# Two attention layers, each followed by a product-key expert block

A Trainium2 kernel in raw Bass, and a series of changes to it. Each change is traced through the code, then its result is given.

Weights stream from HBM through the four slots of `raw`; ScalarE copies each half unit into `whi`, VectorE puts the remainder in `wlo`, and TensorE multiplies both, ordered by `landed`, `hi_done`, `lo_done` and `consumed`. In the first expert phase TensorE, ScalarE and VectorE walk 128 key groups: VectorE sums each PSUM result into one of two `ssum` buffers and ScalarE applies GELU. The first `WHOLE` = 62 results go to rows of `act`; the later rows start as 1.0 from a GpSimd memset and are multiplied by their GELU result in `scale`. From group `MID` = 64 on, VectorE builds one-hot matrices `w1` and `w2` for four tokens, TensorE multiplies them into a PSUM bank, and `merge` multiplies those four token columns of all 128 rows of `act` by that gate. The semaphores `hots_ready`, `gated`, `merged`, `scaled`, `gelu_done` and `blank` order these steps.

## The inputs

The reference program's inputs, by name, type and shape:

~~~text
x: float32 [1, 256, 2048]
rel_bias: float32 [32, 32]
a_norm: float32 [1, 2048]
a_w_qkv: float32 [1, 2048, 6144]
a_q_norm: float32 [1, 64]
a_k_norm: float32 [1, 64]
a_lambda: float32 [1, 4, 64]
a_subln: float32 [1, 128]
a_w_o: float32 [1, 2048, 2048]
kv_norm: float32 [2048]
kv_w: float32 [2048, 512]
kv_k_norm: float32 [64]
b_norm: float32 [1, 2048]
b_w_q: float32 [1, 2048, 2048]
b_q_norm: float32 [1, 64]
b_sinks: float32 [1, 32]
b_w_o: float32 [1, 2048, 2048]
ffn_norm: float32 [2, 2048]
peer_w_query: float32 [2, 2048, 2048]
peer_sub_keys: float32 [2, 2, 128, 128]
peer_u: float32 [2, 16384, 2048]
peer_v: float32 [2, 16384, 2048]
~~~

## The kernel

This version passes the check below. Parts that the changes do not touch are left out, as marked.

~~~python
import math
from contextlib import ExitStack
import numpy as np
import concourse.bass as bass
from concourse import mybir
F32 = mybir.dt.float32
F32R = mybir.dt.float32r
U32 = mybir.dt.uint32
ALU = mybir.AluOpType
ACT = mybir.ActivationFunctionType
AX = mybir.AxisListType
P = 128
D = 2048
T = 256
TT = T // P
KC = D // P
QKV = 3 * D
NB = 512
UNIT = 1024
HALF = UNIT // 2
SPLITS = 4
SLOTS = 4
HEADS = 16
MAPS = 2 * HEADS
HD = 64
KVH = 4
GROUP = MAPS // KVH
CHUNK = 64
BUCKETS = 32
MAX_DIST = 128
RELS = 2 * T - 1
NKEYS = 128
PH = 8
TOPK = 16
EPS = 1e-6
LAM_INIT = 0.8 - 0.6 * math.exp(0.0)
LOWEST = -3.0e38
MASKED = -1.0e30
GT = 4
MERGES = T // GT
MID = NKEYS - MERGES
WHOLE = MID - 2
PHASES = [("qkv", QKV // NB, 8), ("o0", D // NB, 8), ("pq0", KC, 2), ("u0", NKEYS, 2), ("v0", NKEYS, 2),
# ... lines 44 to 49 left out
GROUPS = {name: n for name, n, _ in PHASES}
UNITS = {name: n * k for name, n, k in PHASES}
def build(nc, d):
    ctx = ExitStack()
    with ctx:
        def sb(name, shape, dt=F32, c=ctx):
            return c.enter_context(nc.sbuf_tensor(name, shape, dt))
        def sem(name):
            return ctx.enter_context(nc.semaphore(name))
# ... lines 59 to 104 left out
        with ExitStack() as c:
# ... lines 106 to 110 left out
            with ExitStack() as c2:
                sc = sb("sc", [P, TT, 2 * PH, NKEYS], c=c2)
                sb("sc_pad", [P, 4 * T], c=c2)
                sc2 = sb("sc2", [P, TT, 2 * PH, NKEYS], c=c2)
                cand = sb("cand", [P, TT, PH, TOPK * TOPK], c=c2)
                pqT = sb("pqT", [P, 2 * PH, T], c=c2)
# ... lines 117 to 124 left out
        with ExitStack() as c:
            act = sb("act", [P, NKEYS, T], c=c)
        ps = ctx.enter_context(nc.psum_tensor("ps", [P, 8, NB], F32))
        landed = [sem(f"landed{k}") for k in range(SLOTS)]
# ... lines 129 to 144 left out
        diffs_ready, eg_ready, sel_ready, sel_turned = map(sem, ("diffs_ready", "eg_ready", "sel_ready", "sel_turned"))
        gelu_done, scaled, blank = sem("gelu_done"), sem("scaled"), sem("blank")
        hots_ready, gated, merged = sem("hots_ready"), sem("gated"), sem("merged")
        ahi_ready, alo_ready = sem("ahi_ready"), sem("alo_ready")
        dve_step = sem("dve_step")
        stored = sem("stored")
        N_CONST = 21
        def groups(eng, name, body):
            n = GROUPS[name]
            if n <= 4:
                for g in range(n):
                    body(g, g)
                return
            body(0, 0)
            body(1, 1)
            with eng.Fori(1, n // 2) as i:
                body(i * 2, 0)
                body(i * 2 + 1, 1)
        def pairs(eng, g0, g1, body):
            with eng.Fori(g0 // 2, g1 // 2) as i:
                body(i * 2, 0)
                body(i * 2 + 1, 1)
        def load_units(sp, name):
            src = d[name]
            def load(n, k, wait):
                if wait:
                    sp.wait_ge(lo_done, n * 2 + 2 * (UNIT0[name] - SLOTS + 1))
                sp.dma_start(raw[:, k, :], src[n]).then_inc(landed[k], 16)
            for k in range(SLOTS):
                load(k, k, UNIT0[name] > 0)
            with sp.Fori(1, UNITS[name] // SLOTS) as i:
                for k in range(SLOTS):
                    load(i * SLOTS + k, k, True)
        def is_first(name, half):
            return name == "qkv" and isinstance(half, int) and half < SPLITS
        def split_hi(a, name, half, x):
            h0, k, y = 2 * UNIT0[name], x // 2, x % 2
            if y == 0:
                a.wait_ge(landed[k], (half - x) * (16 // (2 * SLOTS)) + (h0 * 16 // (2 * SLOTS) + 16))
            if not is_first(name, half):
                a.wait_ge(consumed, half + (h0 - SPLITS + 1))
            nc.scalar.activation(whi[:, x % SPLITS, :], raw[:, k, y * HALF:(y + 1) * HALF], ACT.Copy).then_inc(hi_done, 1)
        def split_lo(v, name, half, x):
            h0, k, y = 2 * UNIT0[name], x // 2, x % 2
            v.wait_ge(hi_done, half + (h0 + 1))
            if not is_first(name, half):
                v.wait_ge(consumed, half + (h0 - SPLITS + 1))
            nc.vector.tensor_tensor(wlo[:, x % SPLITS, :], raw[:, k, y * HALF:(y + 1) * HALF],
                                    whi[:, x % SPLITS, :].bitcast(F32), ALU.subtract).then_inc(lo_done, 1)
        def start_hi(a, name):
            for x in range(SPLITS):
                split_hi(a, name, x, x)
        def start_lo(v, name):
            for x in range(SPLITS):
                split_lo(v, name, x, x)
        def started(g, x):
            return isinstance(g, int) and g == 0 and x < SPLITS
        def slot_of(name, k):
            return (GROUP0[name] + k) % 2
        def project_pe(pe, name, n_turned):
            def body(g, k):
                if not (name == "qkv" and isinstance(g, int) and g < 2):
                    pe.wait_ge(evac, g + (GROUP0[name] - 1))
                slot = slot_of(name, k)
                for c in range(KC):
                    if isinstance(g, int) and g == 0:
                        pe.wait_ge(ht_lo, KC * (n_turned - 1) + c + 1)
                    pe.wait_ge(lo_done, g * KC + (2 * UNIT0[name] + c + 1))
                    w_hi, w_lo = whi[:, c % SPLITS, :], wlo[:, c % SPLITS, :]
                    for tt in range(TT):
                        out = ps[:, 2 * slot + tt, :]
                        x_hi, x_lo = hT[:, c, 0, tt * P:(tt + 1) * P], hT[:, c, 1, tt * P:(tt + 1) * P]
                        nc.tensor.matmul(out, x_hi, w_hi, start=(c == 0), stop=False)
                        nc.tensor.matmul(out, x_hi, w_lo, start=False, stop=False)
                        last = nc.tensor.matmul(out, x_lo, w_hi, start=False, stop=(c == KC - 1))
                    last.then_inc(consumed, 1)
            groups(pe, name, body)
        def project_act(a, name):
            def body(g, k):
                for x in range(KC):
                    if not started(g, x):
                        split_hi(a, name, g * KC + x, x % (2 * SLOTS))
            groups(a, name, body)
        def project_dve(v, name, take_out):
            def take(g, k):
                v.wait_ge(consumed, g * KC + (2 * UNIT0[name] + KC))
                for tt in range(TT):
                    last = take_out(g, tt, ps[:, 2 * slot_of(name, k) + tt, :])
                last.then_inc(evac, 1)
            def body(g, k):
                for x in range(KC):
                    if x == SPLITS and not (isinstance(g, int) and g == 0):
                        take(g - 1, k - 1)
                    if not started(g, x):
                        split_lo(v, name, g * KC + x, x % (2 * SLOTS))
            groups(v, name, body)
            take(GROUPS[name] - 1, GROUPS[name] - 1)
        QUART = HALF // P
        GH = KC // QUART
        def columns_pe(pe, name, n_turned, in_groups=groups):
            def body(g, k):
                pe.wait_ge(evac, g + (GROUP0[name] - 1))
                bank = 2 * slot_of(name, k)
                for x in range(GH):
                    if isinstance(g, int) and g == 0:
                        pe.wait_ge(ht_lo, KC * (n_turned - 1) + QUART * (x + 1))
                    pe.wait_ge(lo_done, g * GH + (2 * UNIT0[name] + x + 1))
                    for y in range(QUART):
                        c = QUART * x + y
                        nc.tensor.matmul(ps[:, bank, :], whi[:, x, y * P:(y + 1) * P],
                                         hT[:, c, :, :].rearrange("p s t -> p (s t)"), start=(c == 0), stop=False)
                        last = nc.tensor.matmul(ps[:, bank, 0:T], wlo[:, x, y * P:(y + 1) * P], hT[:, c, 0, :],
                                                start=False, stop=(c == KC - 1))
                    last.then_inc(consumed, 1)
            in_groups(pe, name, body)
        def columns_act(a, name):
            def body(g, k):
                for x in range(GH):
                    if not started(g, x):
                        split_hi(a, name, g * GH + x, GH * (k % 2) + x)
            groups(a, name, body)
        def take_columns(v, name, g, k, take_out):
            v.wait_ge(consumed, g * GH + (2 * UNIT0[name] + GH))
            take_out(g, k, ps[:, 2 * slot_of(name, k), :].rearrange("p (s t) -> p t s", s=2))
        def columns_dve(v, name, take_out):
            def body(g, k):
                for x in range(GH):
                    if not started(g, x):
                        split_lo(v, name, g * GH + x, GH * (k % 2) + x)
                if not (isinstance(g, int) and g == 0):
                    take_columns(v, name, g - 1, (k - 1) % 2, take_out)
            groups(v, name, body)
            take_columns(v, name, GROUPS[name] - 1, 1, take_out)
        def rows_norm_act(a, r):
            for tt in range(TT):
                nc.scalar.activation(xn[:, tt, :], h[:, tt, :], ACT.Square, accum_out=gss[:, tt, 0:1]).then_inc(sq_ready, 1)
            root_act(a, r, 1)
        def root_act(a, r, width):
            a.wait_ge(ms_ready, r + 1)
            nc.scalar.activation(gss[:, :, 0:width], gss[:, :, 0:width], ACT.Sqrt).then_inc(root_ready, 1)
        def roots_dve(v, link, r, width, n):
            nc.vector.tensor_scalar(gss[:, :, 0:width], gss[:, :, 0:width], 1.0 / n, EPS, ALU.mult,
                                    ALU.add).then_inc(ms_ready, 1)
            v.wait_ge(root_ready, r + 1)
            link(nc.vector.reciprocal(grs[:, :, 0:width], gss[:, :, 0:width]))
        def rows_norm_dve(v, link, r):
            v.wait_ge(sq_ready, 2 * (r + 1))
            roots_dve(v, link, r, 1, D)
            for tt in range(TT):
                last = nc.vector.tensor_scalar(xn[:, tt, :], h[:, tt, :], grs[:, tt, 0:1], None, ALU.mult)
            last.then_inc(xn_ready, 1)
        def heads_norm_act(a, r, n_used, src, squares):
            for tt in range(TT):
                if n_used + tt:
                    a.wait_ge(sq_used, 2 * n_used + tt)
                nc.scalar.activation(squares, src(tt), ACT.Square).then_inc(sq_ready, 1)
        def heads_norm_dve(v, link, r, src, squares, n_heads, width, write):
            for tt in range(TT):
                v.wait_ge(sq_ready, 2 * r + tt + 1)
                last = nc.vector.tensor_reduce(gss[:, tt, 0:n_heads], squares.rearrange("p (g e) -> p g e", e=width),
                                               AX.X, ALU.add)
                last.then_inc(sq_used, 1)
            v.wait_ge(sq_used, 2 * (1 + [1, 2, 5, 6].index(r)))
            roots_dve(v, link, r, n_heads, width)
            for tt in range(TT):
                last = write(tt, grs[:, tt, 0:n_heads].unsqueeze(2).to_broadcast([P, n_heads, width]))
            last.then_inc(xn_ready, 1)
        def turn_pe(pe, s, n_xn):
            pe.wait_ge(xn_ready, n_xn)
            for c in range(KC):
                if c >= 4 or s > 0:
                    pe.wait_ge(ht_lo, KC * s + max(c - 3, 0))
                for tt in range(TT):
                    last = nc.tensor.transpose(ps[:, 4 + c % 4, tt * P:(tt + 1) * P], xn[:, tt, c * P:(c + 1) * P], ident[:, :])
                last.then_inc(turned, 1)
        def turn_act(a, s, gain):
            for c in range(KC):
                a.wait_ge(turned, KC * s + c + 1)
                nc.scalar.activation(hT[:, c, 0, :], ps[:, 4 + c % 4, 0:T], ACT.Copy, scale=gain(c)).then_inc(ht_hi, 1)
        def turn_dve(v, s, gain):
            for c in range(KC):
                v.wait_ge(ht_hi, KC * s + c + 1)
                nc.vector.scalar_tensor_tensor(out=hT[:, c, 1, :], in0=ps[:, 4 + c % 4, 0:T], scalar=gain(c),
                                               in1=hT[:, c, 0, :].bitcast(F32), op0=ALU.mult,
                                               op1=ALU.subtract).then_inc(ht_lo, 1)
        KB = (HEADS, KVH)
        COPIED = (0, HEADS // 2 + HEADS)
        def keys_at(b):
            if b < HEADS // 2:
                return kbd[:, b, :, :]
            b -= HEADS // 2
            return qkv[:, b // 4, (b % 4) * 2 * T:(b % 4 + 1) * 2 * T].rearrange("p (m t) -> p m t", m=2)
        ZEROED = (2 + 2 * TT, 4 + 2 * TT)
        def zero_keys_pool(g, layer):
            g.wait_ge(consumed, 2 * UNIT0["o0" if layer == 0 else "o1"])
            g.wait_ge(bias_ready, layer + 1)
            n = min(HEADS // 2, KB[layer])
            done = 0 if layer == 0 else ZEROED[0]
            nc.gpsimd.memset(kbd[0:HD, 0:n, 1, :], 0.0).then_inc(zeroed, 1)
            g.wait_ge(zeroed, done + 1)
# ... lines 345 to 354 left out
        def turn_qk_pe(pe, layer, n_xn):
            pe.wait_ge(xn_ready, n_xn)
            for n in range(HEADS + KB[layer]):
                if n >= 4:
                    b = n - 4
                    if b >= HEADS or b % 2 == 0:
                        pe.wait_ge(qk_act, COPIED[layer] + (b // 2 + 1 if b < HEADS else b - HEADS // 2 + 1))
                    if b >= HEADS or b % 2 == 1:
                        pe.wait_ge(qk_dve, COPIED[layer] + (b // 2 + 1 if b < HEADS else b - HEADS // 2 + 1))
                col = n * P
                for tt in range(TT):
                    last = nc.tensor.transpose(ps[:, 4 + n % 4, tt * P:(tt + 1) * P], qkv[:, tt, col:col + P], ident[:, :])
                last.then_inc(qk_turned, 1)
        def turn_qk_copy(eng, layer, on_act):
            base = 0 if layer == 0 else 2 * HEADS
            for b in range(0 if on_act else 1, HEADS, 2):
                eng.wait_ge(qk_turned, base + b + 1)
                src = ps[:, 4 + b % 4, 0:T]
                if on_act:
                    nc.scalar.activation(qT[:, b, :], src, ACT.Copy, scale=gqk[:, layer:layer + 1]).then_inc(qk_act, 1)
                else:
                    nc.vector.tensor_scalar(qT[:, b, :], src, gqk[:, layer:layer + 1], None, ALU.mult).then_inc(qk_dve, 1)
            for b in range(KB[layer]):
                eng.wait_ge(qk_turned, base + HEADS + b + 1)
# ... lines 379 to 383 left out
        TILES = [(hp, qt) for hp in range(HEADS) for qt in range(TT)]
        def turned_probs(layer, n):
            if layer == 0:
                return pt_sb[:, n % 2, :]
            return qkv[:, n % 2, 9 * NB:10 * NB]
        def attend_pe(pe, layer):
# ... lines 390 to 393 left out
            def scores(n):
                hp, qt = TILES[n]
                keys = P * (qt + 1)
                kb = hp if layer == 0 else 2 * hp // GROUP
                if n0 + n >= 3:
                    pe.wait_ge(s_min, n0 + n - 2)
                out = ps[:, n % 3, :].rearrange("p (m t) -> p m t", m=2)[:, :, 0:keys]
                nc.tensor.matmul(out, qT[:, hp, qt * P:(qt + 1) * P], keys_at(kb)[:, :, 0:keys],
                                 start=True, stop=True).then_inc(scored, 1)
            def turn(n):
                hp, qt = TILES[n]
                if layer == 0:
                    pe.wait_ge(a_ready, n + 1)
                else:
                    pe.wait_ge(p_ready, n0 + n + 1)
                if n0 + n >= 2:
                    pe.wait_ge(pt_ready, n0 + n - 1)
                for m in range(layer + 1):
                    for kt in range(qt + 1):
# ... lines 413 to 416 left out
            def weigh(n):
                hp, qt = TILES[n]
                width = P if layer == 0 else HD
                col = 2 * D + hp * P if layer == 0 else 2 * D + (2 * hp // GROUP) * HD
                pe.wait_ge(pt_ready, n0 + n + 1)
                if n0 + n >= 2:
                    pe.wait_ge(o_done, n0 + n - 1)
                for m in range(layer + 1):
                    for kt in range(qt + 1):
# ... lines 426 to 437 left out
        def attend_act(a, layer):
            n0 = len(TILES) * layer
            def probs(n):
                hp, qt = TILES[n]
                keys = P * (qt + 1)
                a.wait_ge(s_min, n0 + n + 1)
                for m in range(2):
                    if layer == 1:
                        nc.scalar.activation(esink[:, n % 3, m:m + 1], sink[:, 2 * hp + m:2 * hp + m + 1], ACT.Exp,
                                             bias=nmx[:, n % 3, m:m + 1])
                    s = s_sb[:, n % 3, m * T:m * T + keys]
                    last = nc.scalar.activation(s, s, ACT.Exp, bias=nmx[:, n % 3, m:m + 1], scale=-1.0,
                                                accum_out=den[:, n % 3, m:m + 1])
                last.then_inc(p_ready, 1)
            def copy(n):
                hp, qt = TILES[n]
                a.wait_ge(p_turned, n0 + n + 1)
                if n0 + n >= 2:
                    a.wait_ge(pv_done, n0 + n - 1)
                w = (layer + 1) * P * (qt + 1)
                nc.scalar.copy(turned_probs(layer, n)[:, 0:w], ps[:, 3 + n % 2, 0:w]).then_inc(pt_ready, 1)
# ... lines 459 to 463 left out
        def attend_dve(v, layer, link):
            n0 = len(TILES) * layer
            v.wait_ge(bias_ready, layer + 1)
            def least(n):
                hp, qt = TILES[n]
                keys = P * (qt + 1)
                b0 = 0 if qt == 0 else P
                v.wait_ge(scored, n0 + n + 1)
                if n0 + n >= 3:
                    v.wait_ge(p_turned, n0 + n - 2)
                for m in range(2):
                    start = -LOWEST if layer == 0 else nsink[:, 2 * hp + m:2 * hp + m + 1]
# ... lines 476 to 480 left out
            def combine(n):
                hp, qt = TILES[n]
                keys = P * (qt + 1)
                par = n % 3
                v.wait_ge(p_ready, n0 + n + 1)
                if layer == 1:
                    link(nc.vector.tensor_tensor(den[:, par, :], den[:, par, :], esink[:, par, :], ALU.add))
# ... lines 488 to 494 left out
            def out(n):
                hp, qt = TILES[n]
                v.wait_ge(pv_done, n0 + n + 1)
                o = ps[:, 5 + n % 2, :]
                if layer == 0:
                    last = nc.vector.tensor_copy(xn[:, qt, hp * P:(hp + 1) * P], o[:, 0:P])
                else:
                    for m in range(2):
                        last = nc.vector.tensor_scalar(xn[:, qt, (2 * hp + m) * HD:(2 * hp + m + 1) * HD],
                                                       o[:, m * P:m * P + HD], rden[:, n % 3, m:m + 1], None, ALU.mult)
                last.then_inc(o_done, 1)
# ... lines 506 to 512 left out
        def sub_scores_pe(pe, layer):
            pe.wait_ge(evac, GROUP0[f"pq{layer}"] + KC)
            pe.wait_ge(subk_in, 16 * (layer + 1))
            for q in range(8):
                tt, hp0 = q // 4, 4 * (q % 4)
                if q >= 4:
                    pe.wait_ge(sc_copied, 8 * layer + q - 3)
                for x in range(4):
                    last = nc.tensor.matmul(ps[:, 4 + q % 4, x * P:(x + 1) * P], pqT[:, hp0 + x, tt * P:(tt + 1) * P],
                                            subk[:, (hp0 + x) % 2, :], start=True, stop=True)
                last.then_inc(psc_done, 1)
        def sub_scores_act(a, layer):
            for q in range(8):
                tt, hp0 = q // 4, 4 * (q % 4)
                a.wait_ge(psc_done, 8 * layer + q + 1)
                nc.scalar.copy(sc[:, tt, hp0:hp0 + 4, :].rearrange("p a b -> p (a b)"), ps[:, 4 + q % 4, :]).then_inc(sc_copied, 1)
        ROWS = TT * 2 * PH
        CANDS = TT * PH
        STEPS = 3 * TT * 2 * 2
        LOOKUP = ROWS + 1 + CANDS + 1
        SELECTING = LOOKUP + STEPS // 2
        GATES = LOOKUP + 4
        def top16_part(mark, x, vals, idx, src, spare):
            if x == 0:
                mark(nc.vector.max(vals[:, 0:8], src))
            elif x == 1:
                nc.vector.max_index(idx[:, 0:8], vals[:, 0:8], src)
                mark(nc.vector.match_replace(spare, vals[:, 0:8], src, LOWEST))
            elif x == 2:
                mark(nc.vector.max(vals[:, 8:16], spare))
            else:
                mark(nc.vector.max_index(idx[:, 8:16], vals[:, 8:16], spare))
        def select_part(v, layer, mark, marked, g, x):
            v.wait_ge(dve_step, marked())
            if g == 0 and x == 0:
                v.wait_ge(sc_copied, 8 * (layer + 1))
# ... lines 549 to 567 left out
            if g == 0:
                jflat = jf[:, :, :, :].rearrange("p t h k -> p t (h k)")
                if x == 0:
                    nc.vector.tensor_scalar(ja[:, 0, :, :], jflat, 4, None, ALU.logical_shift_right)
                    mark(nc.vector.tensor_scalar(ja[:, 1, :, :], jflat, TOPK - 1, None, ALU.bitwise_and))
                elif x == 1:
                    mark(nc.vector.tensor_copy(itf[:, :, :, :], it[:, :, :, :]))
                elif x == 2:
                    mark(nc.vector.tensor_copy(jaf[:, :, :, :], ja[:, :, :, :]))
                else:
                    sfr = sf[:, :, :, :].rearrange("p t h k -> p (t h) k")
                    nc.vector.tensor_tensor(gate, sfr, sfr[:, :, 0:1].to_broadcast([P, TT * PH, TOPK]), ALU.subtract).then_inc(diffs_ready, 1)
                return
            g -= 1
            if x % 2 == 0:
# ... lines 583 to 588 left out
                if step == 0:
                    mark(nc.vector.tensor_tensor(eq[:, :, :], iota[:, 0:TOPK].unsqueeze(1).to_broadcast([P, n, TOPK]),
                                                 jaf[:, half, tt, hh * n:(hh + 1) * n].unsqueeze(2).to_broadcast([P, n, TOPK]),
                                                 ALU.is_equal))
                elif step == 1:
                    mark(nc.vector.tensor_tensor(eq4, eq4, top.unsqueeze(2).to_broadcast([P, PH // 2, TOPK, TOPK]), ALU.mult))
                else:
                    last = nc.vector.tensor_reduce(sel[:, half, tt, hh * n:(hh + 1) * n], eq[:, :, :], AX.X, ALU.add)
                    if (tt, half, hh) == (TT - 1, 1, 1):
                        last.then_inc(sel_ready, 1)
                    else:
                        mark(last)
            elif x == 1:
                part = LOOKUP + g - GATES - 1
                if part == 0:
                    v.wait_ge(eg_ready, layer + 1)
                    mark(nc.vector.tensor_reduce(ssel[:, :], gate, AX.X, ALU.add))
                elif part == 1:
                    mark(nc.vector.reciprocal(rsel[:, :], ssel[:, :]))
                elif part == 2:
                    mark(nc.vector.tensor_tensor(gate, gate, rsel[:, :].unsqueeze(2).to_broadcast([P, TT * PH, TOPK]), ALU.mult))
        gate = sel[:, 2, :, :].rearrange("p t (h k) -> p (t h) k", k=TOPK)
        def experts_in_pe(pe, layer, n_turned):
            m0 = MERGES * layer
            def merge(g, k):
                b = g - MID
                pe.wait_ge(hots_ready, g + (m0 - MID + 1))
                if not (isinstance(g, int) and b < 2):
                    pe.wait_ge(merged, g + (m0 - MID - 1))
                for x in range(GT):
                    last = nc.tensor.matmul(ps[:, 4 + k, x * P:(x + 1) * P], w1[:, x, :], w2[:, x, :], start=True, stop=True)
                last.then_inc(gated, 1)
            def in_groups(pe, name, body):
# ... lines 622 to 628 left out
                last.then_inc(sel_turned, 1)
                for g in range(SELECTING, MID + 2):
                    body(g, g % 2)
                    if g >= MID:
                        merge(g, g % 2)
                def both(g, k):
                    body(g, k)
                    merge(g, k)
                pairs(pe, MID + 2, NKEYS, both)
            columns_pe(pe, f"u{layer}", n_turned, in_groups)
        def experts_in_act(a, layer):
            name = f"u{layer}"
            a.wait_ge(h_saved, 16 * (layer + 1))
            warm_up = lambda: nc.scalar.activation(warm[:, :], ones[:, :], ACT.Gelu_apprx_tanh)
            def gelu(g, k, to):
                a.wait_ge(evac, g + (GROUP0[name] + 1))
                nc.scalar.activation(to, ssum[:, k, :], ACT.Gelu_apprx_tanh).then_inc(gelu_done, 1)
            def body(g, k, whole=False):
                for x in range(GH):
                    if not started(g, x):
                        split_hi(a, name, g * GH + x, GH * k + x)
                    if x == 1 and not (isinstance(g, int) and g < 2):
                        gelu(g - 2, k, ssum[:, k, :] if whole else act[:, g - 2, :])
            body(0, 0)
            body(1, 1)
            warm_up()
            pairs(a, 2, GATES, body)
            a.wait_ge(diffs_ready, layer + 1)
            nc.scalar.activation(sel[:, 2, :, :], sel[:, 2, :, :], ACT.Exp).then_inc(eg_ready, 1)
            warm_up()
            pairs(a, GATES, WHOLE + 2, body)
            pairs(a, WHOLE + 2, NKEYS, lambda g, k: body(g, k, whole=True))
            gelu(NKEYS - 2, 0, ssum[:, 0, :])
            start_hi(a, f"v{layer}")
            gelu(NKEYS - 1, 1, ssum[:, 1, :])
        def experts_in_dve(v, layer, mark, marked):
            name = f"u{layer}"
            n0, m0, s0 = NKEYS * layer, MERGES * layer, (NKEYS - WHOLE) * layer
            def take(g, k, both):
                if not (isinstance(g, int) and g < 2):
                    if isinstance(g, int) and g < WHOLE + 2:
                        v.wait_ge(gelu_done, g + (n0 - 1))
                    else:
                        v.wait_ge(scaled, g + (s0 - WHOLE - 1))
                nc.vector.tensor_reduce(ssum[:, k, :], both, AX.X, ALU.add).then_inc(evac, 1)
            def hots(g, first):
                t0 = (g - MID) * GT
                if first:
                    for x in range(GT):
                        nc.vector.tensor_scalar(w1[:, x, :], iota[:, :], idxT[:, 0, bass.ds(t0 + x, 1)],
                                                idxT[:, 2, bass.ds(t0 + x, 1)], ALU.is_equal, ALU.mult)
                else:
                    nc.vector.tensor_tensor(w2[:, :, :], iota[:, :].unsqueeze(1).to_broadcast([P, GT, P]),
                                            idxT[:, 1, bass.ds(t0, GT)].unsqueeze(2).to_broadcast([P, GT, P]),
                                            ALU.is_equal).then_inc(hots_ready, 1)
            def merge(g, k, n_scaled):
                v.wait_ge(gated, g + (m0 - MID + 1))
                v.wait_ge(scaled, n_scaled)
                part = act[:, :, bass.ds((g - MID) * GT, GT)]
                nc.vector.tensor_tensor(part, part, ps[:, 4 + k, :].rearrange("p (t j) -> p j t", t=GT), ALU.mult).then_inc(merged, 1)
            def scale(g, k, n_merged):
                v.wait_ge(gelu_done, g + (n0 + 1))
                if n_merged is not None:
                    v.wait_ge(merged, n_merged)
                nc.vector.tensor_tensor(act[:, g, :], act[:, g, :], ssum[:, k, :], ALU.mult).then_inc(scaled, 1)
            def body(g, k):
                straight = isinstance(g, int)
                for x in range(GH):
                    if not started(g, x):
                        split_lo(v, name, g * GH + x, GH * k + x)
                    if straight and g < SELECTING:
                        select_part(v, layer, mark, marked, g, x)
                    if straight and g == MID - 1 and x == 0:
                        v.wait_ge(sel_turned, layer + 1)
                        for n in range(3):
                            last = nc.vector.tensor_copy(idxT[:, n, :], ps[:, 4 + n, 0:T])
                        mark(last)
                    if straight and g == MID + 1 and x == 0:
                        v.wait_ge(dve_step, marked())
                    if not straight or g > MID:
                        if x < 2:
                            hots(g - 1, x == 0)
                        elif x == 2:
                            if straight and g == MID + 1:
                                v.wait_ge(blank, layer + 1)
                            scale(g - 3, (k - 3) % 2, None if straight and g + m0 == MID + 1 else g + (m0 - MID - 1))
                if not (straight and g == 0):
                    take_columns(v, name, g - 1, (k - 1) % 2, take)
                if not straight or g > MID:
                    merge(g - 1, (k - 1) % 2, g + (s0 - MID))
            for g in range(MID + 2):
                body(g, g % 2)
            pairs(v, MID + 2, NKEYS, body)
            hots(NKEYS - 1, True)
            hots(NKEYS - 1, False)
            scale(NKEYS - 3, 1, m0 + MERGES - 1)
            start_lo(v, f"v{layer}")
            take_columns(v, name, NKEYS - 1, 1, take)
            merge(NKEYS - 1, 1, s0 + NKEYS - WHOLE - 2)
            scale(NKEYS - 2, 0, m0 + MERGES)
            scale(NKEYS - 1, 1, m0 + MERGES)
        def experts_out_act(a, layer):
            name = f"v{layer}"
            a.wait_ge(merged, MERGES * (layer + 1))
            def body(j, k):
                if not (isinstance(j, int) and j < 2):
                    a.wait_ge(consumed, j * GH + (2 * UNIT0[name] - GH))
                nc.scalar.activation(ahi[:, k, :], act[:, j, :], ACT.Copy).then_inc(ahi_ready, 1)
                for x in range(GH):
                    if not started(j, x):
                        split_hi(a, name, j * GH + x, GH * k + x)
            body(0, 0)
            body(1, 1)
            a.wait_ge(scaled, (NKEYS - WHOLE) * (layer + 1))
            pairs(a, 2, NKEYS, body)
        def experts_out_dve(v, layer):
            name = f"v{layer}"
            n0 = NKEYS * layer
            def body(j, k):
                v.wait_ge(ahi_ready, j + (n0 + 1))
                if not (isinstance(j, int) and j < 2):
                    v.wait_ge(consumed, j * GH + (2 * UNIT0[name] - GH))
                nc.vector.tensor_tensor(alo[:, k, :], act[:, j, :], ahi[:, k, :].bitcast(F32), ALU.subtract).then_inc(alo_ready, 1)
                for x in range(GH):
                    if not started(j, x):
                        split_lo(v, name, j * GH + x, GH * k + x)
            groups(v, name, body)
            v.wait_ge(consumed, 2 * (UNIT0[name] + UNITS[name]))
            v.wait_ge(h_loaded, 16 * (layer + 1))
            for tt in range(TT):
                for c in range(4):
                    last = nc.vector.tensor_tensor(h[:, tt, c * NB:(c + 1) * NB], h_back[:, tt, c * NB:(c + 1) * NB],
                                                   ps[:, 4 * tt + c, :], ALU.add)
            last.then_inc(h_ready, 1)
        def experts_out_pe(pe, layer):
            name = f"v{layer}"
            n0 = NKEYS * layer
            def body(j, k, first=False, end=False):
                pe.wait_ge(alo_ready, j + (n0 + 1))
                for x in range(GH):
                    pe.wait_ge(lo_done, j * GH + (2 * UNIT0[name] + x + 1))
                    for tt in range(TT):
                        out = ps[:, 4 * tt + x, :]
                        a_hi, a_lo = ahi[:, k, tt * P:(tt + 1) * P], alo[:, k, tt * P:(tt + 1) * P]
                        nc.tensor.matmul(out, a_hi, whi[:, x, :], start=first, stop=False, skip_group_check=True)
                        nc.tensor.matmul(out, a_hi, wlo[:, x, :], start=False, stop=False, skip_group_check=True)
                        last = nc.tensor.matmul(out, a_lo, whi[:, x, :], start=False, stop=end, skip_group_check=True)
                    last.then_inc(consumed, 1)
            body(0, 0, first=True)
            body(1, 1)
            with pe.Fori(1, NKEYS // 2 - 1) as i:
                body(i * 2, 0)
                body(i * 2 + 1, 1)
            body(NKEYS - 2, 0)
            body(NKEYS - 1, 1, end=True)
        gain_of = lambda n: lambda c: gains[:, n, c:c + 1]
        q0_part = lambda tt: qkv[:, tt, 0:2 * D]
# ... lines 786 to 790 left out
        def _(sp):
            for name, _, _ in PHASES:
                load_units(sp, name)
        @block.gpsimd
        def _(g):
# ... lines 796 to 815 left out
            def load_bias(layer):
                for qt in range(TT):
                    src = bass.AP(d["brow"].tensor, T - 1 - qt * P, [[RELS - 1, P], [P * RELS, MAPS], [1, P * (qt + 1)]])
                    b0 = 0 if qt == 0 else P
                    g.dma_start(bias[:, :, b0:b0 + P * (qt + 1)], src).then_inc(toep, 16)
                g.dma_start(pmask[:, :], d["masks"][layer]).then_inc(mask_in, 16)
                g.wait_ge(toep, 32 * (layer + 1))
                g.wait_ge(mask_in, 16 * (layer + 1))
                nc.gpsimd.tensor_tensor(bias[:, :, :], bias[:, :, :], pmask[:, :].unsqueeze(1).to_broadcast([P, MAPS, 3 * P]),
                                        ALU.add).then_inc(bias_ready, 1)
            def peer_side(layer):
                g.dma_start(subk[:, :, :], d["subk"][layer]).then_inc(subk_in, 16)
                g.wait_ge(evac, GROUP0[f"pq{layer}"])
                g.dma_start(d["h_store"], h[:, :, :]).then_inc(h_saved, 16)
                g.wait_ge(h_saved, 16 * (layer + 1))
                g.wait_ge(sel_ready, layer + 1)
                nc.gpsimd.memset(act[:, WHOLE:NKEYS, :], 1.0).then_inc(blank, 1)
                g.wait_ge(consumed, 2 * UNIT0[f"v{layer}"])
                g.dma_start(h_back[:, :, :], d["h_store"]).then_inc(h_loaded, 16)
# ... lines 835 to 846 left out
        def _(a):
# ... lines 848 to 856 left out
            root_act(a, 1, 64)
            turn_qk_copy(a, 0, True)
            attend_act(a, 0)
            a.wait_ge(o_done, 2 * HEADS)
# ... lines 861 to 902 left out
        def _(v):
            steps = [0]
            def mark(ins):
                steps[0] += 1
                ins.then_inc(dve_step, 1)
            def marked():
                return steps[0]
            def link(ins):
                mark(ins)
                v.wait_ge(dve_step, marked())
            def into_qkv(g, tt, src):
                return nc.vector.tensor_copy(qkv[:, tt, bass.ds(g * NB, NB)], src)
            def into_kv(g, tt, src):
                nc.vector.tensor_copy(k1_part(tt), src[:, 0:2 * P])
                return nc.vector.tensor_copy(qkv[:, tt, 2 * D:2 * D + 2 * P], src[:, 2 * P:4 * P])
            def into_h(g, tt, src):
                to = h[:, tt, g * NB:(g + 1) * NB]
                return nc.vector.tensor_tensor(to, to, src, ALU.add)
            def into_pqT(g, k, both):
                nc.vector.tensor_reduce(pqT[:, g, :], both, AX.X, ALU.add).then_inc(evac, 1)
# ... lines 923 to 929 left out
            nc.vector.tensor_scalar(gsub[:, :], gcol[:, 4:5], 1.0 - LAM_INIT, None, ALU.mult)
            nc.vector.tensor_scalar(nsink[:, :], sink[:, :], -1.0, None, ALU.mult).then_inc(setup, 1)
            v.wait_ge(lame, 1)
            link(nc.vector.tensor_tensor(nlam[:, :], lam2[:, 1:2], lam2[:, 0:1], ALU.subtract))
# ... lines 934 to 941 left out
            def in_place(view, n, width):
                def write(tt, r):
                    x = view(tt).rearrange("p (g e) -> p g e", e=width)
                    return nc.vector.tensor_tensor(x, x, r, ALU.mult)
                return write
# ... lines 947 to 968 left out
            def doubled(tt, r):
                k = k1_part(tt).rearrange("p (g e) -> p g e", e=HD)
                to = qkv[:, tt, D:D + NB].rearrange("p (g m e) -> p g m e", g=KVH, m=2)
                nc.vector.tensor_tensor(to[:, :, 0, :], k, r, ALU.mult)
                return nc.vector.tensor_tensor(to[:, :, 1, :], k, r, ALU.mult)
# ... lines 974 to 988 left out
        def _(pe):
            pe.wait_ge(consts, 16 * N_CONST)
            nc.tensor.matmul(ps[0:MAPS, 7, 0:RELS], qkv[0:BUCKETS, 1, 2 * NB:2 * NB + MAPS], qkv[0:BUCKETS, 1, NB:NB + RELS],
                             start=True, stop=True).then_inc(rel_done, 1)
            turn_pe(pe, 0, 1)
            project_pe(pe, "qkv", 1)
# ... lines 995 to 1017 left out
def bucket_one_hot():
    rel = np.arange(-(T - 1), T)
    half = BUCKETS // 2
    exact = half // 2
    n = np.abs(rel)
    nf = np.maximum(n, 1).astype(np.float32)
    large = exact + (np.log(nf / np.float32(exact)) / np.float32(math.log(MAX_DIST / exact)) * (half - exact)).astype(np.int32)
    bucket = np.where(rel > 0, half, 0) + np.where(n < exact, n, np.minimum(large, half - 1))
    return (bucket[None, :] == np.arange(BUCKETS)[:, None]).astype(np.float32)
def attention_masks():
    q, k = np.arange(T)[:, None] // CHUNK, np.arange(T)[None, :] // CHUNK
    seen = np.stack([k <= q, (k <= q) & (k >= q - 1)])
    full = np.where(seen, 0.0, MASKED).astype(np.float32)
    return np.concatenate([full[:, :P, :P], full[:, P:, :]], axis=2)
def as_rows(w):
    k, n = w.shape
    return np.ascontiguousarray(w.reshape(k // 256, 2, P, n // NB, NB).transpose(3, 0, 2, 1, 4)).reshape(-1, P, UNIT)
def as_columns(w):
    k, n = w.shape
    return np.ascontiguousarray(w.reshape(2, 8, P, n // P, P).transpose(3, 0, 2, 1, 4)).reshape(-1, P, UNIT)
def experts_as_columns(u):
    return np.ascontiguousarray(u.reshape(NKEYS, NKEYS, 2, 8, P).transpose(1, 2, 4, 3, 0)).reshape(-1, P, UNIT)
def experts_as_rows(v):
    return np.ascontiguousarray(v.reshape(NKEYS, NKEYS, 2, UNIT).transpose(1, 2, 0, 3)).reshape(-1, P, UNIT)
def kernel(**inputs):
# ... lines 1043 to 1046 left out
    arrays = {
        "x": x["x"], "rel": x["rel_bias"], "buckets": bucket_one_hot(), "masks": attention_masks(),
        "ident": np.eye(P, dtype=np.float32), "iota": np.tile(np.arange(P, dtype=np.float32), (P, 1)),
# ... lines 1050 to 1063 left out
    d = {name: nc.dram_tensor(f"in_{name}", a.shape, F32, kind="ExternalInput").ap() for name, a in arrays.items()}
    d["out"] = nc.dram_tensor("out_0", (1, T, D), F32, kind="ExternalOutput").ap()
    d["brow"] = nc.dram_tensor("brow", (MAPS, P, RELS), F32, kind="Internal").ap()
    d["h_store"] = nc.dram_tensor("h_store", (P, TT, D), F32, kind="Internal").ap()
# ... lines 1068 to 1071 left out
~~~

## The check

Each version is built for the chip and then run in the instruction-level simulator with its race detector on. The run must end, and the outputs must be finite and agree with the reference within bounds. A version can fail by a data race (a PSUM bank conflict among them), a semaphore race, a deadlock, NaN or inf, wrong values, a read of memory that it has not written, or a refusal by the build. The simulator fills memory that was never written with NaN and refuses most reads of bytes that still belong to an earlier tile.

## Change 1, to the kernel above

~~~diff
--- before.py
+++ after.py
@@ -683,13 +683,13 @@
                                             ALU.is_equal).then_inc(hots_ready, 1)
             def merge(g, k, n_scaled):
                 v.wait_ge(gated, g + (m0 - MID + 1))
-                v.wait_ge(scaled, n_scaled)
+                if n_scaled is not None:
+                    v.wait_ge(scaled, n_scaled)
                 part = act[:, :, bass.ds((g - MID) * GT, GT)]
                 nc.vector.tensor_tensor(part, part, ps[:, 4 + k, :].rearrange("p (t j) -> p j t", t=GT), ALU.mult).then_inc(merged, 1)
             def scale(g, k, n_merged):
                 v.wait_ge(gelu_done, g + (n0 + 1))
-                if n_merged is not None:
-                    v.wait_ge(merged, n_merged)
+                v.wait_ge(merged, n_merged)
                 nc.vector.tensor_tensor(act[:, g, :], act[:, g, :], ssum[:, k, :], ALU.mult).then_inc(scaled, 1)
             def body(g, k):
                 straight = isinstance(g, int)
@@ -703,28 +703,27 @@
                         for n in range(3):
                             last = nc.vector.tensor_copy(idxT[:, n, :], ps[:, 4 + n, 0:T])
                         mark(last)
+                    if straight and g == MID and x == 1:
+                        v.wait_ge(dve_step, marked())
                     if straight and g == MID + 1 and x == 0:
-                        v.wait_ge(dve_step, marked())
+                        v.wait_ge(gelu_done, n0 + WHOLE)
+                        v.wait_ge(blank, layer + 1)
                     if not straight or g > MID:
-                        if x < 2:
-                            hots(g - 1, x == 0)
-                        elif x == 2:
-                            if straight and g == MID + 1:
-                                v.wait_ge(blank, layer + 1)
-                            scale(g - 3, (k - 3) % 2, None if straight and g + m0 == MID + 1 else g + (m0 - MID - 1))
+                        if x == 0:
+                            merge(g - 1, (k - 1) % 2, None if straight and g == MID + 1 else g + (s0 - MID - 1))
+                        elif x == 1:
+                            scale(g - 3, (k - 3) % 2, g + (m0 - MID))
+                    if (not straight or g >= MID) and x in (1, 2):
+                        hots(g, x == 1)
                 if not (straight and g == 0):
                     take_columns(v, name, g - 1, (k - 1) % 2, take)
-                if not straight or g > MID:
-                    merge(g - 1, (k - 1) % 2, g + (s0 - MID))
             for g in range(MID + 2):
                 body(g, g % 2)
             pairs(v, MID + 2, NKEYS, body)
-            hots(NKEYS - 1, True)
-            hots(NKEYS - 1, False)
             scale(NKEYS - 3, 1, m0 + MERGES - 1)
             start_lo(v, f"v{layer}")
+            merge(NKEYS - 1, 1, s0 + NKEYS - WHOLE - 2)
             take_columns(v, name, NKEYS - 1, 1, take)
-            merge(NKEYS - 1, 1, s0 + NKEYS - WHOLE - 2)
             scale(NKEYS - 2, 0, m0 + MERGES)
             scale(NKEYS - 1, 1, m0 + MERGES)
         def experts_out_act(a, layer):
~~~

In `experts_in_dve` the change builds `hots(g)` within group g, moves `merge(g - 1)` and `scale(g - 3)` earlier in the group, and rearranges their waits. Two things are to be checked: whether `hots(g)` writes `w1` and `w2` only after PE has finished reading them for group g - 1, and whether each `merge` finds every earlier write to `act` complete, the first one included.

In group g > 64, `merge(g - 1, ...)` stands at x = 0 and `hots(g, x == 1)` writes `w1` at x = 1 and `w2` at x = 2. The merge waits for `gated` at g - 64 + m0, raised by the last matmul of PE's group g - 1; the Trainium skill, "TensorE: Matmul & The Clock Gate", has matmuls complete in program order. Both writes follow that wait. Group 64 has no earlier merge in its layer; layer 0's last merge has waited for all 64 counts. From DVE's group g - 1, PE's merge of g - 1 needs only the hots and splits, and its other waits on DVE are met in earlier groups, so no circle closes.

Before `merge(64)`, group 65 waits for `gelu_done` at n0 + 62, covering rows 0 to 61, and for `blank`, covering rows 62 to 127. No `scale` has run in that layer, so `None` omits nothing. In a later group g, scales 62 to g - 4 precede the merge: g - 65 of them, which with s0 is exactly `g + (s0 - MID - 1)`. After the loop `scale(125)` is the 64th, and the last merge awaits s0 + 64.

Verdict: it passes the check.

Result: the version passed the check.

## Change 2, on top of change 1

~~~diff
--- before.py
+++ after.py
@@ -720,10 +720,12 @@
             for g in range(MID + 2):
                 body(g, g % 2)
             pairs(v, MID + 2, NKEYS, body)
+            hots(NKEYS - 1, True)
+            hots(NKEYS - 1, False)
             scale(NKEYS - 3, 1, m0 + MERGES - 1)
             start_lo(v, f"v{layer}")
+            take_columns(v, name, NKEYS - 1, 1, take)
             merge(NKEYS - 1, 1, s0 + NKEYS - WHOLE - 2)
-            take_columns(v, name, NKEYS - 1, 1, take)
             scale(NKEYS - 2, 0, m0 + MERGES)
             scale(NKEYS - 1, 1, m0 + MERGES)
         def experts_out_act(a, layer):
~~~

After the paired loop in `experts_in_dve` the change adds both halves of `hots(NKEYS - 1)` and puts the last `take_columns` before the last `merge`. Two things are to be checked: whether `w1` and `w2` are written there only when no PE matmul may still read them, and whether `hots_ready` rises by exactly the count per layer that the PE `merge` waits assume.

In the version it starts from, `body(127)` already issues `scale(124, ...)` at x = 1 and, right after it, the four `w1` writes of `hots(127)`. Between these and the added `hots(NKEYS - 1, True)`, VectorE waits on `hi_done` and `consumed` for two splits, then in `take_columns` on `consumed` and in `take` for `scaled` at 126 + s0 - 63 = s0 + 63. That count is `scale(124)`, the operation just before the `w1` writes. `consumed` reaches only group 126's matmuls, which precede PE's merge of 127; the wait on `gated` for that merge stands further down.

So the first added write hits `w1[:, 0, :]` with nothing covering the write in `body(127)`, nor PE's read. The values are identical, so this rewrite alone changes no value in `w1`, but the detector meets an unordered pair.

`hots_ready` now rises 65 times per layer, 64 in the groups and one after. In layer 1, PE's `merge(64)` waits for 65, already reached. That miscount is real but lies later than layer 0's `w1` write.

Verdict: it fails with a data race.

Result: the version failed with a data race.

~~~text
RaceCondition: Single-core race (core 0)
WRITE(w1) without proper synchronization with prior op WRITE(w1) which is DVE instruction #2080, but this WRITE is only synchronized with DVE instructions through #2079.
Prior Instruction I-6203 : DVE TensorScalarPtr out=[dt.float32@w1_set:[[512, 128], [1, 128]]] in=[dt.float32@iota_set:[[128, 128], [1, 128]], dt.float32@idxT_set:R[DVE_tmp_6208][[768, 128], [1, 1]], dt.float32@idxT_set:R[DVE_tmp_6214][[768, 128], [1, 1]]] op0=AluOpType.is_equal reverse0=False op1=AluOpType.mult reverse1=False apply_transpose=False is_tensor_scalar_addr=False is_scalar_tensor_tensor=False is_tensor_tensor_scan=False negate_second_output=False 
[cut]
~~~

## Change 3, on top of change 1

~~~diff
--- before.py
+++ after.py
@@ -681,10 +681,10 @@
                     nc.vector.tensor_tensor(w2[:, :, :], iota[:, :].unsqueeze(1).to_broadcast([P, GT, P]),
                                             idxT[:, 1, bass.ds(t0, GT)].unsqueeze(2).to_broadcast([P, GT, P]),
                                             ALU.is_equal).then_inc(hots_ready, 1)
-            def merge(g, k, n_scaled):
+            def merge(g, k):
                 v.wait_ge(gated, g + (m0 - MID + 1))
-                if n_scaled is not None:
-                    v.wait_ge(scaled, n_scaled)
+                if not (isinstance(g, int) and g == MID):
+                    v.wait_ge(scaled, g + (s0 - MID))
                 part = act[:, :, bass.ds((g - MID) * GT, GT)]
                 nc.vector.tensor_tensor(part, part, ps[:, 4 + k, :].rearrange("p (t j) -> p j t", t=GT), ALU.mult).then_inc(merged, 1)
             def scale(g, k, n_merged):
@@ -710,7 +710,7 @@
                         v.wait_ge(blank, layer + 1)
                     if not straight or g > MID:
                         if x == 0:
-                            merge(g - 1, (k - 1) % 2, None if straight and g == MID + 1 else g + (s0 - MID - 1))
+                            merge(g - 1, (k - 1) % 2)
                         elif x == 1:
                             scale(g - 3, (k - 3) % 2, g + (m0 - MID))
                     if (not straight or g >= MID) and x in (1, 2):
@@ -722,7 +722,7 @@
             pairs(v, MID + 2, NKEYS, body)
             scale(NKEYS - 3, 1, m0 + MERGES - 1)
             start_lo(v, f"v{layer}")
-            merge(NKEYS - 1, 1, s0 + NKEYS - WHOLE - 2)
+            merge(NKEYS - 1, 1)
             take_columns(v, name, NKEYS - 1, 1, take)
             scale(NKEYS - 2, 0, m0 + MERGES)
             scale(NKEYS - 1, 1, m0 + MERGES)
~~~

The change drops the `n_scaled` argument of `merge` and computes the count awaited on `scaled` from g, with no wait when g is the integer `MID`. Two things are to be checked: whether the count awaited by `merge(NKEYS - 1, 1)` covers the write of `act` by `scale(NKEYS - 3, ...)`, and whether the wait is skipped only for the first `merge` of each layer.

After the loop come `scale(NKEYS - 3, 1, ...)`, four splits in `start_lo`, then `merge(NKEYS - 1, 1)`. Scales 62 to 125 are 64 per layer, so `scale(125)` is the 64th; it writes `act[:, 125, :]`. The merge reads four columns of all 128 rows and waits for `scaled` at 127 + s0 - 64 = s0 + 63, which `scale(124)` satisfies. Inside the loop the merge precedes its group's scale, so the formula fits there; here the scale comes first. `gated` rests on PE waits raised before `scale(125)`, and `hi_done` on `evac` through `take(126)`, also earlier. Row 125 is read with no semaphore after its write.

The skip needs an integer g of 64. Integer calls are `merge(64)` from `body(65)` and `merge(127)`; the paired loop passes expressions. Only the first merge skips, which is right.

The Trainium skill, "VectorE: DVE Perf Modes", measured one intervening Vector operation removing such stale reads, and four splits intervene, so by that measurement the read on a chip should not be stale, but the detector still finds no semaphore between the two.

Verdict: it fails with a data race.

Result: the version failed with a data race.

~~~text
RaceCondition: Single-core race (core 0)
READ(act) without proper synchronization with prior op WRITE(act) which is DVE instruction #2088, but this READ is only synchronized with DVE instructions through #2087.
Prior Instruction I-6283 : DVE TensorTensor wait:S[merged]>=63 out=[dt.float32@act_set+32000:[[32768, 128], [1, 256]]] in=[dt.float32@act_set+32000:[[32768, 128], [1, 256]], dt.float32@ssum_set+256:[[512, 128], [1, 256]]] op=AluOpType.mult  update:S[scaled]++1
Current Instruction I-6298 : DVE TensorTensor wait:S[scaled]>=63 out=[dt.float32@act_set+252:[[32768, 128], [256, 128], [1, 4]]] in=[dt.float32@act_set+252:[[32768, 128], [256, 128], [1, 4]], dt.float32@ps_set+2560:[[4096, 128], [1, 128], [128, 4]]] op=AluOpType.mult  update:S[merged]++1
~~~
